# A change to a kernel

A Trainium2 kernel in raw Bass. Each change is traced through the code before it is run; then its result is given, and at the end why.

## The inputs

From the reference program:

~~~python
D_MODEL = 1024
BATCH = 1
SEQ = 4096
DEPTH = 1
DEC_BATCH = 8
DEC_SEQ = 16
PAST_LEN = 1024
CHUNK = 64
PLE_DIM = 256
H_A = 8
DK = 64
DV = 64
W_A = H_A * DV
QKV_A = 2 * H_A * DK + H_A * DV
CONV_W = 4
H_B = 8
D_B = 64
W_B = H_B * D_B
LEFT_CHUNKS = 8
BAND_PAST = LEFT_CHUNKS * CHUNK
MAX_REL = 128
N_REL = 2 * MAX_REL + 1
D_MIX = W_A + W_B
SPLIT_SIZES = (QKV_A, H_A, H_A, W_A, W_B, W_B, W_B, W_B)
D_PROJ = sum(SPLIT_SIZES)
EPS = 1e-6
kernel_name = 'hybrid_gdn_chunkband_streaming_step'
_drawn_inputs = setup_inputs
def setup_inputs(seed: int = 0) -> dict:
    key = jax.random.key(seed)
    ks = jax.random.split(key, 24)
    f32 = jnp.float32
    def nrm(k, shape, s):
        return jax.random.normal(k, shape, f32) * s
    wc = min(BAND_PAST, PAST_LEN)
    dt = jnp.exp(jax.random.uniform(ks[12], (DEPTH, H_A), f32, math.log(1e-3), math.log(1e-1)))
    return {
        'x_prompt': nrm(ks[0], (BATCH, SEQ, D_MODEL), 1.0),
        'x_sample': nrm(ks[1], (DEC_BATCH, DEC_SEQ, D_MODEL), 1.0),
        'state_conv': nrm(ks[2], (DEPTH, DEC_BATCH, CONV_W - 1, QKV_A), 1.0),
        'state_gdn': nrm(ks[3], (DEPTH, DEC_BATCH, H_A, DK, DV), 0.3),
        'cache_k': nrm(ks[4], (DEPTH, DEC_BATCH, wc, H_B, D_B), 1.0),
        'cache_v': nrm(ks[5], (DEPTH, DEC_BATCH, wc, H_B, D_B), 1.0),
        'p_prompt': nrm(ks[6], (DEPTH, BATCH, SEQ, PLE_DIM), 1.0),
        'p_sample': nrm(ks[7], (DEPTH, DEC_BATCH, DEC_SEQ, PLE_DIM), 1.0),
        'ln_g': 1.0 + nrm(ks[8], (DEPTH, D_MODEL), 0.05),
        'w_in': nrm(ks[9], (DEPTH, D_MODEL, D_PROJ), D_MODEL ** -0.5),
        'conv_w': nrm(ks[10], (DEPTH, CONV_W, QKV_A), CONV_W ** -0.5),
        'a_log': jnp.log(jax.random.uniform(ks[11], (DEPTH, H_A), f32, 1.0, 16.0)),
        'dt_bias': dt + jnp.log(-jnp.expm1(-dt)),
        'gdn_norm_g': 1.0 + nrm(ks[13], (DEPTH, DV), 0.05),
        'q_norm_g': 1.0 + nrm(ks[14], (DEPTH, D_B), 0.05),
        'k_norm_g': 1.0 + nrm(ks[15], (DEPTH, D_B), 0.05),
        'rel_bias': nrm(ks[16], (DEPTH, H_B, N_REL), 0.5),
        'w_out': nrm(ks[17], (DEPTH, D_MIX, D_MODEL), D_MIX ** -0.5),
        'w_ple_proj': nrm(ks[18], (DEPTH, PLE_DIM, D_MODEL), PLE_DIM ** -0.5),
        'ple_norm_g': 1.0 + nrm(ks[19], (DEPTH, D_MODEL), 0.05),
        'w_ple_gate': nrm(ks[20], (DEPTH, D_MODEL, D_MODEL), D_MODEL ** -0.5),
    }
def setup_inputs(seed=0):
    import zlib
    import numpy as np
    out = dict(_drawn_inputs(seed))
    spreads = {}
    factors = {'cache_k': 2.782,
     'gdn_norm_g': 3.034,
     'q_norm_g': 8.0,
     'rel_bias': 5.279,
     'ple_norm_g': 3.501}
    for name, (base, spread) in spreads.items():
        noise = np.random.default_rng([zlib.crc32(name.encode()), seed]).standard_normal(out[name].shape)
        drawn = base * np.exp(spread * noise) if base else spread * noise
        out[name] = jnp.asarray(drawn.astype(out[name].dtype))
    for name, factor in factors.items():
        out[name] = (out[name] * factor).astype(out[name].dtype)
    return out
~~~

## The kernel

This version passes the check below. Parts that the changes do not touch are left out, as marked.

~~~python
from contextlib import ExitStack
import concourse.bass as bass
import numpy as np
from concourse import mybir
F32 = mybir.dt.float32
F32R = mybir.dt.float32r
ACT = mybir.ActivationFunctionType
ALU = mybir.AluOpType
AX = mybir.AxisListType
P = 128
EPS = 1e-6
class Phase:
# ... lines 13 to 15 left out
    def sb(self, name, shape, dt=F32):
        return self.stack.enter_context(self.nc.sbuf_tensor(name, shape, dt))
    def ps(self, name, shape, dt=F32):
        return self.stack.enter_context(self.nc.psum_tensor(name, shape, dt))
    def sem(self, name):
        self.sems.append(self.nc.alloc_semaphore(name=name))
        return self.sems[-1]
# ... lines 23 to 28 left out
    for sem, value in regs:
# ... lines 30 to 39 left out
def matmul3(nc, out, x_hi, x_lo, w_hi, w_lo, first, last):
    nc.tensor.matmul(out, x_hi, w_hi, start=first, stop=False)
    nc.tensor.matmul(out, x_hi, w_lo, start=False, stop=False)
    return nc.tensor.matmul(out, x_lo, w_hi, start=False, stop=last)
# ... lines 44 to 47 left out
def weight_hi(e, k, stages, hi, there, hi_ok):
    e.wait_ge(there[k], 16)
    e.activation(hi[k], stages[k % len(stages)], ACT.Copy).then_inc(hi_ok, 1)
def weight_lo(v, k, stages, hi, lo, hi_ok, lo_ok):
    v.wait_ge(hi_ok, k + 1)
    v.tensor_tensor(lo[k], stages[k % len(stages)], hi[k].bitcast(F32), ALU.subtract).then_inc(lo_ok, 1)
def project_a(nc, d, s):
    D, KT, QKV = s.D, s.D // P, s.QKV
    TILES = s.SEQ // P + 1
    BLOCKS = s.SEQ // (2 * P)
# ... lines 58 to 79 stand in the diff
        kq = [ph.sb(f"a_kq{i}", [P, 512]) for i in range(2)]
        qsq = ph.sb("a_qsq", [P, PAIRS, N])
# ... lines 82 to 87 stand in the diff
        var = ph.sb("a_var", [P, 2])
        rstd = ph.sb("a_rstd", [P, 2])
        neg_half = ph.sb("a_neg_half", [P, 2])
        dt_b = ph.sb("a_dt", [2 * HA, 1])
        alog = ph.sb("a_alog", [2 * HA, 1])
# ... lines 93 to 106 stand in the diff
        rated = ph.sem("a_rated")
        w_in = [ph.sem(f"a_w_in{i}") for i in range(SLOTS)]
# ... lines 109 to 117 left out
        full_ok = ph.sem("a_full_ok")
        hi_ok = ph.sem("a_hi_ok")
        lo_ok = ph.sem("a_lo_ok")
        grp_ok = ph.sem("a_grp_ok")
        evac = ph.sem("a_evac")
        halo_in = ph.sem("a_halo_in")
        halo_ok = ph.sem("a_halo_ok")
        conv = ph.sem("a_conv")
        silu = ph.sem("a_silu")
        kq_ps = ph.sem("a_kq_ps")
        kq_ok = ph.sem("a_kq_ok")
        kq_out = [ph.sem(f"a_kq_out{i}") for i in range(2)]
        qsq_ok = ph.sem("a_qsq_ok")
        rows_ps = ph.sem("a_rows_ps")
        rows_ok = ph.sem("a_rows_ok")
        rows_out = ph.sem("a_rows_out")
        ab_ok = ph.sem("a_ab_ok")
        ab_v = ph.sem("a_ab_v")
        ab_s = ph.sem("a_ab_s")
        spilled = [ph.sem(f"a_spilled{i}") for i in range(2)]
# ... lines 138 to 147 stand in the diff
                eng.wait_ge(w_lo_g, upto // 2)
        def lo_part(eng, m, done):
            k, a, b = PIECES[m]
            eng.wait_ge(w_hi_ok, m + 1)
            eng.tensor_tensor(w_lo[:, k, a:b], stage[m % SLOTS][:, 0:b - a], w_hi[:, k, a:b].bitcast(F32),
                              ALU.subtract).then_inc(done, 1)
        block = stack.enter_context(nc.Block())
        @block.sync
        def _(sp):
# ... lines 157 to 167 stand in the diff
                e = f % 2
                for c2 in range(2):
                    there = d.kq[4 * b + f // 2 * 2 + c2, e * PAIRS:(e + 1) * PAIRS]
                    sp.dma_start(there.rearrange("a x j i -> j (a x) i"),
                                 kq[e][c2 * C:(c2 + 1) * C, :].rearrange("j (a i) -> j a i", a=2 * PAIRS)).then_inc(kq_out[e], 16)
            def store_rows(b):
                sp.wait_ge(rows_ok, b + 1)
                for p in range(PAIRS):
                    sp.dma_start(d.ssqT[p::PAIRS, b * N:(b + 1) * N], ssq_rows[32 * p:32 * p + 2, :])\
                        .then_inc(rows_out, 16)
# ... lines 178 to 189 stand in the diff
            load_x(1)
            for m, (k, a, b) in enumerate(PIECES):
# ... lines 192 to 197 stand in the diff
                            sp.dma_start(taps[:, j, :], d.conv_w[j, :].rearrange("(g p) -> p g", p=P)).then_inc(consts, 16)
                        sp.wait_ge(cleared, 2)
                        sp.dma_start(dt_b[0:HA, :], d.dt_bias.rearrange("(h o) -> h o", o=1)).then_inc(consts, 16)
                        sp.dma_start(alog[0:HA, :], d.a_log.rearrange("(h o) -> h o", o=1)).then_inc(consts, 16)
                if m == 16:
                    load_x(2)
                    spill(0)
# ... lines 205 to 239 stand in the diff
            pool.memset(neg_half[:, :], -0.5).then_inc(filled, 1)
            pool.memset(pair_ones[:, :], 0.0).then_inc(filled, 1)
# ... lines 242 to 247 left out
            def norm(t):
                a = t % 2
                pool.wait_ge(ssq_ok, t + 1)
                pool.tensor_scalar(var[:, a:a + 1], ssq[:, a:a + 1], 1.0 / D, EPS, ALU.mult, ALU.add).then_inc(var_ok, 1)
                pool.wait_ge(var_ok, t + 1)
                pool.tensor_tensor(rstd[:, a:a + 1], var[:, a:a + 1], neg_half[:, a:a + 1], ALU.pow).then_inc(rstd_ok, 1)
            def halos(b, g):
                n = G * b + g
                x = raw[n % RING]
                if n >= RING:
                    pool.wait_ge(conv, TAPS * (n - RING + 1))
                if b:
                    pool.wait_ge(halo_ok, n - G + 1)
                pool.tensor_copy(x[:, 0:HALO], halo[:, g, :]).then_inc(halo_in, 1)
                pool.wait_ge(halo_in, n + 1)
                pool.wait_ge(evac, n + 1)
                pool.tensor_copy(halo[:, g, :], x[:, N:]).then_inc(halo_ok, 1)
            def query_squares(b):
                x = act[b % 2][:, 0:PAIRS, :]
                pool.wait_ge(silu, G * b + PAIRS)
                if b:
                    pool.wait_ge(rows_ps, b)
                pool.tensor_tensor(qsq[:, :, :], x, x, ALU.mult).then_inc(qsq_ok, 1)
            norm(0)
            norm(1)
            for i in range(HALVES // 2):
                lo_part(pool, 2 * i + 1, w_lo_g)
            for b in range(BLOCKS):
                ahead = list(tiles_of(b + 1))
                for g in range(G):
# ... lines 278 to 287 stand in the diff
        def _(e):
            def square(t):
                e.wait_ge(x_in[t % 2], 16 * (t // 2 + 1))
                if t:
                    e.wait_ge(ssq_ok, t)
                e.activation(squares[:, :], x_raw[t % 2][:, :], ACT.Square, accum_out=ssq[:, t % 2:t % 2 + 1]).then_inc(ssq_ok, 1)
            def scale(t):
# ... lines 295 to 306 stand in the diff
                e.activation(w_hi[:, k, a:b], stage[m % SLOTS][:, 0:b - a], ACT.Copy).then_inc(w_hi_ok, 1)
            def conv_silu(b, g):
                e.wait_ge(conv, TAPS * (G * b + g + 1))
                e.activation(act[b % 2][:, g, :], act[b % 2][:, g, :], ACT.Silu).then_inc(silu, 1)
            def take_kq(b, f):
                n = 4 * b + f
                e.wait_ge(kq_ps, n + 1)
                if n >= 2:
                    e.wait_ge(kq_out[f % 2], 32 * (n // 2))
                e.activation(kq[f % 2][:, :], psK[:, :], ACT.Copy).then_inc(kq_ok, 1)
            def take_rows(b):
                e.wait_ge(rows_ps, b + 1)
                if b:
                    e.wait_ge(rows_out, 16 * PAIRS * b)
                e.activation(ssq_rows[:, :], psAB[:, N:], ACT.Copy).then_inc(rows_ok, 1)
            square(0)
            square(1)
            scale(0)
            hi_part(0)
            hi_part(1)
            scale(1)
            for m in range(2, HALVES):
                hi_part(m)
                if m == 4:
                    split_hi(0)
                if m == 8:
# ... lines 333 to 362 stand in the diff
                            square(ahead[0])
                        if g == 1:
                            scale(ahead[0])
                        if g == 4:
                            split_hi(ahead[0])
                    if len(ahead) > 1:
                        if g == 5:
                            square(ahead[1])
                        if g == 6:
# ... lines 372 to 384 stand in the diff
            def transposes(t):
                pe.wait_ge(scaled, t + 1)
                if t:
                    pe.wait_ge(full_ok, t)
                for k in range(KT):
                    last = nc.tensor.transpose(psT[:, k * P:(k + 1) * P], x_raw[t % 2][:, k * P:(k + 1) * P], ident[:, :])
                last.then_inc(xT_ps, 1)
            def product(out, cols, b, n, first):
                for k in range(KT):
                    if first is not None:
                        weights_ready(pe, first + k + 1)
# ... lines 396 to 401 stand in the diff
                pe.wait_ge(silu, G * b + 2 * PAIRS)
                if n:
                    pe.wait_ge(kq_ok, n)
                rows_e = slice(f % 2 * C, (f % 2 + 1) * C)
                for p in range(PAIRS):
                    for c2 in range(2):
                        at = slice(a * P + c2 * C, a * P + (c2 + 1) * C)
                        last = nc.tensor.matmul(psK[c2 * C:(c2 + 1) * C, p * 2 * C:(p + 1) * 2 * C], x[rows_e, PAIRS + p, at],
                                                x[rows_e, p:p + PAIRS + 1:PAIRS, at], start=True, stop=True)
# ... lines 411 to 442 stand in the diff
            v.memset(alog[:, :], 0.0).then_inc(cleared, 1)
            v.memset(gate[:, :], 1.0).then_inc(cleared, 1)
            v.memset(gate_s[:, :], 1.0).then_inc(cleared, 1)
            v.wait_ge(cleared, 4)
            v.memset(gate[:, 0:N:C], 0.0).then_inc(cleared, 1)
            v.memset(gate_s[:, 0:N:s.DECT], 0.0).then_inc(cleared, 1)
            v.wait_ge(cleared, 6)
            v.wait_ge(ln_in, 16)
            def full(t):
                v.wait_ge(xT_ps, t + 1)
# ... lines 453 to 464 stand in the diff
                x = raw[n % RING]
                v.wait_ge(evac, n + 1)
                v.wait_ge(halo_in, n + 1)
                if b >= 2 and g == 0:
                    v.wait_ge(stored[b % 2], 16 * (b // 2))
                    v.wait_ge(kq_ps, 4 * (b - 1))
                    v.wait_ge(qsq_ok, b - 1)
                out = act[b % 2][:, g, :]
                done = TAPS * n
                v.tensor_scalar(out, x[:, 0:N], taps[:, 0, g:g + 1], None, ALU.mult).then_inc(conv, 1)
# ... lines 475 to 507 stand in the diff
                    full(0)
                if i == 3:
                    split_lo(0)
                if i == 4:
                    full(1)
                if i == 5:
                    split_lo(1)
            v.wait_ge(consts, 16 * (TAPS + 2))
            v.wait_ge(rated, 1)
            for b in range(BLOCKS):
                ahead = list(tiles_of(b + 1))
                if b == 1:
                    v.wait_ge(w_lo_g, HALVES)
                for g in range(G):
# ... lines 522 to 537 stand in the diff
QKS = 3
def column_parts(j, first, last):
    cuts = (first, COLS_A, last) if first == 0 else (first, last)
    return [(a, min(b, j)) for a, b in zip(cuts, cuts[1:]) if a < j]
def solve_plan(units, own, budget):
    C = 64
    HALF = C // 2
    def row_cost(j, first, last, per, fixed):
        return sum(2 * ((c1 - c0) * (C - 1 - j) * per + fixed) for c0, c1 in column_parts(j, first, last))
    def column_cost(j):
        return row_cost(j, 0, HALF, 1 / 960, 0.17) + (0.7 if j == 1 or j % COPIED == 0 else 0.0)
    v, g, e, sp = [], [], [], []
# ... lines 550 to 561 left out
    for n in range(GROUPS):
# ... lines 563 to 571 left out
        for m in range(8):
            sp += [("sqk", n, m)]
            ahead = 8 * n + m - 1 + QKS
# ... lines 575 to 612 left out
    when, at, left = {}, {k: 0 for k in lists}, {k: 0.0 for k in lists}
    for u in range(-own, units + 200):
        late = u >= units
        for k, todo in lists.items():
            left[k] = 1e9 if late else min(left[k], 0.0) + budget(k, u)
            own_steps = {y for y, _ in todo}
            while at[k] < len(todo) and left[k] > 0:
                step, cost = todo[at[k]]
# ... lines 621 to 630 left out
def project_b(nc, d, s):
    D, KT = s.D, s.D // P
    TILES = s.SEQ // P + 1
# ... lines 634 to 637 left out
    C, HA = s.DV, s.HA
    CHUNKS = (TILES - 1) * P // C
    CC = CHUNKS // GROUPS
    LEAD, XBUFS, BANKS, STAGES, PRE, FILL, LAG = 2, 2, 5, 2, 4, 6, 3
# ... lines 642 to 666 left out
    with ExitStack() as stack:
        ph = Phase(nc, stack)
        w_hi = [ph.sb(f"b_w_hi{i}", [P, KT, W], F32R) for i in range(3)]
        w_lo = [ph.sb(f"b_w_lo{i}", [P, KT, W], F32R) for i in range(3)]
        stage = [ph.sb(f"b_stage{i}", [P, W]) for i in range(STAGES)]
        x_full = [ph.sb(f"b_x_full{i}", [P, KT, P]) for i in range(2)]
        xT_hi = [ph.sb(f"b_xT_hi{i}", [P, KT, P], F32R) for i in range(XBUFS)]
        xT_lo = [ph.sb(f"b_xT_lo{i}", [P, KT, P], F32R) for i in range(XBUFS)]
        ROWS = 3
# ... lines 676 to 688 left out
        decays = ph.sb("b_decays", [P, 2, C])
# ... lines 690 to 699 left out
        w_in = [ph.sem(f"b_w_in{i}") for i in range(STAGES)]
# ... lines 701 to 703 left out
        hi_ok = ph.sem("b_hi_ok")
# ... lines 705 to 713 left out
        stored = [ph.sem(f"b_stored{i}") for i in range(ROWS)]
# ... lines 715 to 739 left out
        def out_free(eng, u):
            if u >= ROWS:
                eng.wait_ge(stored[u % ROWS], 16 * (u // ROWS))
# ... lines 743 to 752 left out
        def recurrence(eng, counter, tmp, n, j, first, last, made, col=None):
            N, U = matrices(n)
# ... lines 755 to 757 left out
            if col is not None:
                if j == 1 or j % COPIED == 0:
                    block = slice(j // COPIED * COPIED, (j // COPIED + 1) * COPIED)
                    eng.tensor_copy(col[:, :, :], N[:, :, block].rearrange("p i j -> p j i")).then_inc(counter, 1)
# ... lines 762 to 775 left out
            for x, (c0, c1) in enumerate(parts):
                eng.wait_ge(counter, made["mult", x])
                eng.tensor_tensor(U[:, c0:c1, j + 1:], U[:, c0:c1, j + 1:], views[x], ALU.add).then_inc(counter, 1)
# ... lines 779 to 784 left out
        def _(sp):
            def load_x(n):
                if n >= 2:
                    sp.wait_ge(lo_ok, n - 1)
                sp.dma_start(x_full[n % 2][:, :, :], d.xT[visits[n][0]]).then_inc(x_in[n % 2], 16)
            def load_w(seg, k):
# ... lines 791 to 793 left out
                there, ok, count = staged(seg, k)
                at = FIRST + seg * W
                sp.dma_start(there, d.w_in[k * P:(k + 1) * P, at:at + W]).then_inc(ok, 16)
            def store(u):
                n, seg = units[u]
                if u in gains:
                    sp.wait_ge(gained, gains.index(u) + 1)
                elif u < HEADS:
                    sp.wait_ge(normed, u + 1)
                else:
                    sp.wait_ge(taken, u - HEADS + 1)
                t = visits[n][0]
                sp.dma_start(d.rows_b[t * P:(t + 1) * P, seg * W:(seg + 1) * W], rows[u % ROWS][:, :])\
                    .then_inc(stored[u % ROWS], 16)
            def solve(u):
                for step in plan["sp"].get(u, ()):
                    kind, n, m = (step + (0, 0))[:3]
# ... lines 811 to 841 left out
                    else:
                        sp.wait_ge(v_beta, n + 1)
                        sp.wait_ge(g_beta, 2 * (n + 1))
                        U = matrices(n)[1]
# ... lines 846 to 878 left out
        def _(pool):
# ... lines 880 to 884 left out
            def solve(u):
                for step in plan["g"].get(u, ()):
                    kind, n, x = (step + (0, 0))[:3]
                    N, U = matrices(n)
# ... lines 889 to 940 left out
        def _(e):
            def weight(seg, k):
                there, ok, count = staged(seg, k)
# ... lines 944 to 947 left out
            def split_hi(n):
                e.wait_ge(x_in[n % 2], 16 * (n // 2 + 1))
                if n >= XBUFS:
                    e.wait_ge(prod, ends[n - XBUFS] + 1)
                e.activation(xT_hi[n % XBUFS][:, :, :], x_full[n % 2][:, :, :], ACT.Copy).then_inc(hi_ok, 1)
            def solve(u):
                for step in plan["e"].get(u, ()):
                    kind, n, x = (step + (0, 0))[:3]
# ... lines 956 to 966 left out
                    else:
                        N, U = matrices(n)
# ... lines 969 to 1022 left out
        def _(v):
# ... lines 1024 to 1028 left out
            def split_lo(n):
                v.wait_ge(hi_ok, n + 1)
                v.tensor_tensor(xT_lo[n % XBUFS][:, :, :], x_full[n % 2][:, :, :], xT_hi[n % XBUFS][:, :, :].bitcast(F32),
                                ALU.subtract).then_inc(lo_ok, 1)
            def solve(u):
                for step in plan["v"].get(u, ()):
                    kind, n, x = (step + (0, 0))[:3]
                    N, U = matrices(n)
# ... lines 1037 to 1112 left out
    G, TAPS, HALO = s.QKV // P, s.CONVW, s.CONVW - 1
# ... lines 1114 to 1117 left out
        ph = Phase(nc, stack)
        xs = ph.sb("c_xs", [P, G, NS, HALO + TS])
        fresh = ph.sb("c_fresh", [P, G, P])
        last = ph.sb("c_last", [P, G, HALO])
# ... lines 1122 to 1135 left out
        conv = ph.sem("c_conv")
        silu = ph.sem("c_silu")
        rows_ps = ph.sem("c_rows_ps")
        rows_ok = ph.sem("c_rows_ok")
        stored = ph.sem("c_stored")
# ... lines 1141 to 1210 left out
    def next(self):
        return self.plus(1)
# ... lines 1213 to 1220 left out
    ok = j <= i
# ... lines 1222 to 1228 left out
    H, C = s.HA, s.DV
# ... lines 1230 to 1235 left out
        ph = Phase(nc, stack)
# ... lines 1237 to 1254 left out
        S = some("S", [P, PAIRS, C], 2)
# ... lines 1256 to 1305 left out
        stored = [ph.sem(f"d_stored{i}") for i in range(2)]
# ... lines 1307 to 1341 left out
            def store(t):
                sp.wait_ge(g_out, t + 1)
                sp.dma_start(d.mixed[t * P:(t + 1) * P, 0:W], out[t % 2][:, :]).then_inc(stored[t % 2], 16)
# ... lines 1345 to 1594 left out
    H, C = s.HA, s.DV
# ... lines 1596 to 1615 left out
        ph = Phase(nc, stack)
# ... lines 1617 to 1631 left out
        KT, QT, KS, QS = (ph.sb(f"e_{k}", [P, PAIRS, P]) for k in ("KT", "QT", "KS", "QS"))
# ... lines 1633 to 1636 left out
        S = ph.sb("e_S", [P, PAIRS, NS, P])
# ... lines 1638 to 1648 left out
        stored = ph.sem("e_stored")
# ... lines 1650 to 1721 left out
            def transposes(bank, src):
                for p in range(PAIRS):
                    last = nc.tensor.transpose(ps[bank][:, p * P:(p + 1) * P], src(p), ident[:, :])
                last.then_inc(t_ok, 1)
# ... lines 1726 to 1911 left out
    H, N = s.HB, s.NREL
    with ExitStack() as stack:
        ph = Phase(nc, stack)
        ext = ph.sb("r_ext", [H, s.EXT])
        loaded, filled, stored = ph.sem("r_loaded"), ph.sem("r_filled"), ph.sem("r_stored")
# ... lines 1917 to 1932 left out
def attend(nc, d, s):
    NT = s.SEQ // P
    H, C = s.HB, s.DB
    PAIRS, W = H // 2, H * C
    BACK = s.BAND // P
    KEYS = s.BAND + P
# ... lines 1939 to 1943 left out
        ph = Phase(nc, stack)
        KT = ph.sb("f_KT", [P, PAIRS, s.SEQ])
# ... lines 1946 to 1950 left out
        neg = [ph.sb(f"f_neg{i}", [P, KEYS]) for i in range(2)]
# ... lines 1952 to 1988 left out
        stored = [ph.sem(f"f_stored{i}") for i in range(2)]
# ... lines 1990 to 2022 left out
            def store(a):
                sp.wait_ge(out_ok, a.t + 1)
                sp.dma_start(d.mixed[slice(a.t * P, (a.t + 1) * P), W:2 * W], out[a.b][:, :]).then_inc(stored[a.b], 16)
# ... lines 2026 to 2259 left out
def attend_sample(nc, d, s):
    NS, TS = s.DECB, s.DECT
    H, C = s.HB, s.DB
    PAIRS, W = H // 2, H * C
    KT, KEYS = s.BAND // P, s.BAND + TS
# ... lines 2265 to 2269 left out
        ph = Phase(nc, stack)
# ... lines 2271 to 2284 left out
        neg, prob = ph.sb("g_neg", [P, KEYS]), ph.sb("g_prob", [P, KEYS])
# ... lines 2286 to 2288 left out
        own = ph.sb("g_own", [P, H])
# ... lines 2290 to 2309 left out
        stored = ph.sem("g_stored")
# ... lines 2311 to 2510 left out
def combine(nc, d, s):
    D, KT = s.D, s.D // P
# ... lines 2513 to 2515 left out
    TILES = s.SEQ // P + 1
    BANK = 512
    HALVES = D // BANK
    WEIGHTS = PT + MT + KT
# ... lines 2520 to 2522 left out
        ph = Phase(nc, stack)
        w_hi = ph.sb("h_w_hi", [P, WEIGHTS, D], F32R)
        w_lo = ph.sb("h_w_lo", [P, WEIGHTS, D], F32R)
# ... lines 2526 to 2545 left out
        psG = ph.ps("h_psG", [P, D])
        consts = ph.sem("h_consts")
        filled = ph.sem("h_filled")
        w_in = [ph.sem(f"h_w_in{k}") for k in range(WEIGHTS)]
# ... lines 2550 to 2561 left out
        stored = [ph.sem(f"h_stored{i}") for i in range(2)]
# ... lines 2563 to 2666 left out
            def product(ps, hi, lo, first_k, kt, done, each_half):
                for n in range(HALVES):
                    for k in range(kt):
                        last = matmul3(nc, ps[:, half(n)], hi[:, k, :], lo[:, k, :], w_hi[:, first_k + k, half(n)],
                                       w_lo[:, first_k + k, half(n)], k == 0, k == kt - 1)
                    if each_half or n == HALVES - 1:
                        last.then_inc(done, 1)
# ... lines 2674 to 2777 left out
    d.x_p, d.x_s = x_prompt[0], x_sample.rearrange("b t c -> (b t) c")
    d.ln_g, d.w_in, d.conv_w, d.a_log, d.dt_bias = ln_g[0], w_in[0], conv_w[0], a_log[0], dt_bias[0]
# ... lines 2780 to 2790 left out
        return nc.dram_tensor(name, shape, F32, kind="Internal").ap()
    T = s.SEQ + P
    d.qkvT = scratch("qkvT", [s.QKV, T])
    d.gcT = scratch("gcT", [s.HA, T])
    d.betaT = scratch("betaT", [s.HA, T])
# ... lines 2796 to 2803 left out
    d.rawT_s = scratch("rawT_s", [s.QKV, P])
    d.mixed = scratch("mixed", [T, 2 * s.HB * s.DB])
    d.xT = scratch("xT", [T // P + 1, P, s.D // P, P])
# ... lines 2807 to 2821 left out
    _, s.SEQ, s.D = inputs["x_prompt"].shape
    s.DECB, s.DECT, _ = inputs["x_sample"].shape
    _, s.CONVW, s.QKV = inputs["conv_w"].shape
    s.HA = inputs["a_log"].shape[1]
# ... lines 2826 to 2849 left out
~~~

## The check

Each version is built for the chip and then run in the instruction-level simulator with its race detector on. The run must end, and the outputs must be finite and agree with the reference within bounds. A version can fail by a data race, a semaphore race, a deadlock, NaN or inf, wrong values, a read of memory that it has not written, or a refusal by the build. The simulator fills memory that was never written with NaN and refuses most reads of bytes that still belong to an earlier tile.

## Change 1, to the kernel above

~~~diff
--- before.py
+++ after.py
@@ -58,22 +58,28 @@
     G = QKV // P
     HA, N, HALO, TAPS = s.HA, 2 * P, s.CONVW - 1, s.CONVW
     C = s.DV
-    WCOLS = QKV + 2 * HA
+    PARTS, PCOLS, ROWS_S = 4, 32, 3
+    MIDDLE = BLOCKS // 2
+    SAMPLE = 2 * MIDDLE + 2
+    order = list(range(SAMPLE)) + [TILES - 1] + list(range(SAMPLE, TILES - 1))
+    sets = list(range(MIDDLE + 1)) + [None] + list(range(MIDDLE + 1, BLOCKS))
     PAIRS = HA // 2
     RING, SLOTS = 6, 7
-    CUTS = [0, 3 * P, 6 * P, 9 * P, WCOLS]
+    CUTS = [0, 3 * P, 6 * P, 9 * P, QKV]
     PIECES = [(k, CUTS[i], CUTS[i + 1]) for i in range(4) for k in range(KT)]
     WIDEST = max(b - a for k, a, b in PIECES)
     HALVES = len(PIECES) // 2
     with ExitStack() as stack:
         ph = Phase(nc, stack)
-        w_hi = ph.sb("a_w_hi", [P, KT, WCOLS], F32R)
-        w_lo = ph.sb("a_w_lo", [P, KT, WCOLS], F32R)
+        w_hi = ph.sb("a_w_hi", [P, KT, QKV], F32R)
+        w_lo = ph.sb("a_w_lo", [P, KT, QKV], F32R)
         x_raw = [ph.sb(f"a_x{i}", [P, D]) for i in range(2)]
         squares = ph.sb("a_squares", [P, D], mybir.dt.bfloat16)
         x_full = [ph.sb(f"a_x_full{i}", [P, KT, P]) for i in range(2)]
-        xT_hi = [ph.sb(f"a_xT_hi{i}", [P, KT, N], F32R) for i in range(2)]
-        xT_lo = [ph.sb(f"a_xT_lo{i}", [P, KT, N], F32R) for i in range(2)]
+        room = [N + P if b == MIDDLE % 2 else N for b in range(2)]
+        xT_hi = [ph.sb(f"a_xT_hi{i}", [P, KT, room[i]], F32R) for i in range(2)]
+        xT_lo = [ph.sb(f"a_xT_lo{i}", [P, KT, room[i]], F32R) for i in range(2)]
+        raw_s = [ph.sb(f"a_raw_s{i}", [P, P]) for i in range(ROWS_S)]
         raw = [ph.sb(f"a_raw{i}", [P, HALO + N]) for i in range(RING)]
         halo = ph.sb("a_halo", [P, G, HALO])
         act = [ph.sb(f"a_act{i}", [P, G, N]) for i in range(2)]
@@ -82,6 +88,7 @@
         ssq_rows = ph.sb("a_ssq_rows", [P, N])
         pair_ones = ph.sb("a_pair_ones", [P, 32])
         taps = ph.sb("a_taps", [P, TAPS, G])
+        w_ab = ph.sb("a_w_ab", [P, KT, PCOLS])
         lnT = ph.sb("a_lnT", [P, KT])
         ident = ph.sb("a_ident", [P, P])
         ssq = ph.sb("a_ssq", [P, 2])
@@ -93,14 +100,18 @@
         rate = ph.sb("a_rate", [2 * HA, 1])
         gate = ph.sb("a_gate", [2 * HA, N])
         gate_s = ph.sb("a_gate_s", [2 * HA, N])
-        xa, na, u, en, w, ln_w, c, sp_, gc, beta = (ph.sb(f"a_{k}", [2 * HA, N]) for k in (
-            "xa", "na", "u", "en", "w", "ln_w", "c", "softplus", "gc", "beta"))
+        xa, na, u, en, ln_w, sp_, gc, beta = (ph.sb(f"a_{k}", [2 * HA, N]) for k in (
+            "xa", "na", "u", "en", "ln_w", "softplus", "gc", "beta"))
+        w, c = na, u
         nx, rx, g_, bden = sp_, c, ln_w, w
         psT = ph.ps("a_psT", [P, KT * P])
         psG = [ph.ps(f"a_psG{i}", [P, 512]) for i in range(4)]
         psAB = ph.ps("a_psAB", [P, 512])
         psK = ph.ps("a_psK", [P, 512])
         ln_in = ph.sem("a_ln_in")
+        w_ab_in = ph.sem("a_w_ab_in")
+        evac_s = ph.sem("a_evac_s")
+        rows_s = [ph.sem(f"a_rows_s{i}") for i in range(ROWS_S)]
         consts = ph.sem("a_consts")
         filled = ph.sem("a_filled")
         cleared = ph.sem("a_cleared")
@@ -138,10 +149,34 @@
         stored = [ph.sem(f"a_stored{i}") for i in range(2)]
         ab_stored = ph.sem("a_ab_stored")
         last_rows = ph.sem("a_last_rows")
-        V_AB, S_AB = 11, 3
+        V_AB, S_AB = 10 + PARTS, 3
         stage = [act[1][:, :, :].rearrange("p g n -> p (g n)")[:, i * WIDEST:(i + 1) * WIDEST] for i in range(SLOTS)]
         def tiles_of(b):
-            return range(2 * b, min(2 * b + 2, TILES))
+            if b == BLOCKS:
+                return range(0)
+            first = 2 * b + (1 if b > MIDDLE else 0)
+            return range(first, first + (3 if b == MIDDLE else 2))
+        def place(t):
+            b = next(b for b in range(BLOCKS) if t in tiles_of(b))
+            return b, t - tiles_of(b)[0]
+        def ab_done(q):
+            before = sum(len(sets_tiles(x)) for x in range(q + 1))
+            return before
+        def sets_tiles(q):
+            return [SAMPLE] if sets[q] is None else [t for t in tiles_of(sets[q]) if t != SAMPLE]
+        gate_steps = {(b, g): [] for b in range(BLOCKS) for g in range(G)}
+        for q, b in enumerate(sets):
+            at, own = (MIDDLE, (9, 10, 11, 12, 13, 14, 15)) if b is None else (b, (0, 1, 2, 3, 4, 5, 6)) if b == MIDDLE else \
+                (b, (4, 5, 6, 7, 8, 9, 10)) if b == MIDDLE + 1 else (b, (5, 6, 7, 8, 9, 10, 11)) if b == 0 else \
+                (b, (0, 1, 3, 4, 6, 7, 8))
+            for kind, g in zip(("sum", "neg", "exp", "plus", "ln", "scan", "beta"), own):
+                gate_steps[at + g // G, g % G].append((kind, q))
+        product_at = {(0, 2): [0, 1], (MIDDLE, 8): [SAMPLE]}
+        for b in range(1, BLOCKS):
+            for x, t in enumerate(t for t in tiles_of(b) if t != SAMPLE):
+                product_at[(b - 1, (9, 11)[x]) if b != MIDDLE + 1 else (b, 1 + x)] = [t]
+        def stores_of(upto):
+            return sum(32 if b is None else 64 for b in sets[:upto])
         def weights_ready(eng, upto):
             eng.wait_ge(w_lo_v, (upto + 1) // 2)
             if upto > 1:
@@ -157,11 +192,11 @@
             def load_x(t):
                 if t >= 2:
                     sp.wait_ge(xT_ps, t - 1)
-                src = d.x_p[t * P:(t + 1) * P, :] if t < TILES - 1 else d.x_s
+                src = d.x_p[order[t] * P:(order[t] + 1) * P, :] if t != SAMPLE else d.x_s
                 sp.dma_start(x_raw[t % 2][:, :], src).then_inc(x_in[t % 2], 16)
             def spill(t):
                 sp.wait_ge(full_ok, t + 1)
-                sp.dma_start(d.xT[t], x_full[t % 2][:, :, :]).then_inc(spilled[t % 2], 16)
+                sp.dma_start(d.xT[order[t]], x_full[t % 2][:, :, :]).then_inc(spilled[t % 2], 16)
             def store_kq(b, f):
                 n = 4 * b + f
                 sp.wait_ge(kq_ok, n + 1)
@@ -178,12 +213,20 @@
             def store(b):
                 sp.wait_ge(silu, G * (b + 1))
                 sp.dma_start(d.qkvB[b], act[b % 2][:, :, :]).then_inc(stored[b % 2], 16)
-                sp.wait_ge(ab_v, V_AB * (b + 1))
-                n = N // C
+            def store_s(g):
+                sp.wait_ge(evac_s, g + 1)
+                sp.dma_start(d.rawT_s[g * P:(g + 1) * P, :], raw_s[g % ROWS_S][:, :]).then_inc(rows_s[g % ROWS_S], 16)
+            def store_gates(q):
+                sp.wait_ge(ab_v, V_AB * (q + 1))
+                b, n, ok = sets[q], N // C, ab_stored
+                if b is None:
+                    sp.dma_start(d.gcT[:, s.SEQ:], gc[0:HA, 0:P]).then_inc(ok, 16)
+                    sp.dma_start(d.betaT[:, s.SEQ:], beta[HA:2 * HA, 0:P]).then_inc(ok, 16)
+                    return
                 for x, there in ((gc[0:HA, :], d.gcC), (beta[HA:2 * HA, :], d.betaC)):
                     for e in range(2):
                         sp.dma_start(there[n * b:n * (b + 1), e * PAIRS:(e + 1) * PAIRS].rearrange("n h i -> h n i"),
-                                     x[e::2, :].rearrange("h (n i) -> h n i", n=n)).then_inc(ab_stored, 16)
+                                     x[e::2, :].rearrange("h (n i) -> h n i", n=n)).then_inc(ok, 16)
             load_x(0)
             with nc.allow_non_contiguous_dma(reason="small per-channel constants, once"):
                 sp.dma_start(lnT[:, :], d.ln_g.rearrange("(k p) -> p k", p=P)).then_inc(ln_in, 16)
@@ -192,6 +235,8 @@
                 if m >= SLOTS:
                     weights_ready(sp, m - SLOTS + 1)
                 sp.dma_start(stage[m % SLOTS][:, 0:b - a], d.w_in[k * P:(k + 1) * P, a:b]).then_inc(w_in[m % SLOTS], 16)
+                if m == 12:
+                    sp.dma_start(w_ab[:, :, :], d.w_in[:, QKV:QKV + PCOLS].rearrange("(k p) c -> p k c", p=P)).then_inc(w_ab_in, 16)
                 if m == 5:
                     with nc.allow_non_contiguous_dma(reason="small per-channel constants, once"):
                         for j in range(TAPS):
@@ -205,35 +250,42 @@
                 if m == 20:
                     load_x(3)
                     spill(1)
-            for b in range(BLOCKS + 1):
+            for b in range(BLOCKS):
                 if b:
                     for f in range(4):
                         store_kq(b - 1, f)
-                for t in tiles_of(b + 1):
+                        if b == MIDDLE:
+                            store_s(f)
+                for x, t in enumerate(tiles_of(b + 1)):
                     if t + 2 < TILES:
                         load_x(t + 2)
                     spill(t)
-                    if b and t % 2 == 0:
+                    if b == MIDDLE:
+                        for g in (range(4, 8), range(8, G))[x]:
+                            store_s(g)
+                    if b and x == 1:
                         store_rows(b - 1)
-                if b == BLOCKS:
+                    if b == MIDDLE + 1 and x == 0:
+                        store_gates(sets.index(None))
+                if b == BLOCKS - 1:
                     store_rows(b - 1)
-                else:
-                    store(b)
+                store_gates(sets.index(b))
+                store(b)
+            for f in range(4):
+                store_kq(BLOCKS - 1, f)
+            store_rows(BLOCKS - 1)
             with nc.allow_non_contiguous_dma(reason="three columns, once"):
                 sp.wait_ge(halo_ok, G * BLOCKS)
                 sp.dma_start(d.lastT.rearrange("(g p) t -> p g t", p=P), halo[:, :, :]).then_inc(last_rows, 16)
-            sp.wait_ge(evac, G * (BLOCKS + 1))
-            sp.dma_start(d.rawT_s.rearrange("(g p) t -> p g t", p=P), act[0][:, :, 0:P]).then_inc(last_rows, 16)
-            sp.wait_ge(ab_v, V_AB * (BLOCKS + 1))
-            sp.dma_start(d.gcT[:, s.SEQ:], gc[0:HA, 0:P]).then_inc(ab_stored, 16)
-            sp.dma_start(d.betaT[:, s.SEQ:], beta[HA:2 * HA, 0:P]).then_inc(ab_stored, 16)
             for i in range(2):
                 sp.wait_ge(stored[i], 16 * (BLOCKS // 2))
                 sp.wait_ge(kq_out[i], 32 * 2 * BLOCKS)
                 sp.wait_ge(spilled[i], 16 * ((TILES + 1 - i) // 2))
             sp.wait_ge(rows_out, 16 * PAIRS * BLOCKS)
-            sp.wait_ge(ab_stored, 64 * BLOCKS + 32)
-            sp.wait_ge(last_rows, 32)
+            sp.wait_ge(ab_stored, stores_of(len(sets)))
+            sp.wait_ge(last_rows, 16)
+            for i in range(ROWS_S):
+                sp.wait_ge(rows_s[i], 16 * (G // ROWS_S))
         @block.gpsimd
         def _(pool):
             identity(pool, ident, filled)
@@ -278,10 +330,12 @@
                     halos(b, g)
                     if b == 0 and g < HALVES // 2:
                         lo_part(pool, HALVES + 2 * g + 1, w_lo_g)
-                    if g == 0:
+                    if g == 0 and ahead:
                         norm(ahead[0])
                     if g == 5 and len(ahead) > 1:
                         norm(ahead[1])
+                    if g == 8 and len(ahead) > 2:
+                        norm(ahead[2])
                     if g == 8:
                         query_squares(b)
         @block.scalar
@@ -295,12 +349,11 @@
                 e.wait_ge(rstd_ok, t + 1)
                 e.activation(x_raw[t % 2][:, :], x_raw[t % 2][:, :], ACT.Copy, scale=rstd[:, t % 2:t % 2 + 1]).then_inc(scaled, 1)
             def split_hi(t):
-                b, a = t // 2, t % 2
+                b, a = place(t)
                 e.wait_ge(full_ok, t + 1)
                 if b >= 2:
                     e.wait_ge(grp_ok, G * (b - 1))
-                    e.wait_ge(ab_ok, b - 1)
-                e.activation(xT_hi[b % 2][:, :, a * P:(a + 1) * P], x_full[a][:, :, :], ACT.Copy).then_inc(hi_ok, 1)
+                e.activation(xT_hi[b % 2][:, :, a * P:(a + 1) * P], x_full[t % 2][:, :, :], ACT.Copy).then_inc(hi_ok, 1)
             def hi_part(m):
                 k, a, b = PIECES[m]
                 e.wait_ge(w_in[m % SLOTS], 16 * (m // SLOTS + 1))
@@ -333,30 +386,36 @@
                     split_hi(1)
             e.wait_ge(consts, 16 * (TAPS + 2))
             e.activation(rate[:, :], alog[:, :], ACT.Exp).then_inc(rated, 1)
-            for b in range(BLOCKS + 1):
+            def gates(kind, q):
+                at, n = V_AB * q + PARTS, N if sets[q] is not None else P
+                if kind == "exp":
+                    e.wait_ge(ab_v, at + 2)
+                    e.activation(u[:, :], na[:, :], ACT.Exp).then_inc(ab_s, 1)
+                    e.activation(en[:, :], xa[:, :], ACT.Exp, scale=-1.0).then_inc(ab_s, 1)
+                elif kind == "ln":
+                    e.wait_ge(ab_v, at + 3)
+                    e.activation(ln_w[:, :], w[:, :], ACT.Ln).then_inc(ab_s, 1)
+            for b in range(BLOCKS):
                 ahead = list(tiles_of(b + 1))
                 for g in range(G):
                     n = G * b + g
                     e.wait_ge(grp_ok, n + 1)
-                    if b == BLOCKS:
-                        if g == 0:
-                            e.wait_ge(stored[0], 16 * (BLOCKS // 2))
-                            e.wait_ge(kq_ps, 4 * (BLOCKS - 1))
-                            e.wait_ge(qsq_ok, BLOCKS - 1)
-                        e.activation(act[0][:, g, 0:P], psG[g % 4][:, 0:P], ACT.Copy).then_inc(evac, 1)
-                    else:
-                        if n >= RING:
-                            e.wait_ge(conv, TAPS * (n - RING + 1))
-                            e.wait_ge(halo_ok, n - RING + 1)
-                        e.activation(raw[n % RING][:, HALO:], psG[g % 4][:, 0:N], ACT.Copy).then_inc(evac, 1)
-                        if g >= 1:
-                            conv_silu(b, g - 1)
+                    if b == MIDDLE:
+                        if g >= ROWS_S:
+                            e.wait_ge(rows_s[g % ROWS_S], 16 * (g // ROWS_S))
+                        e.activation(raw_s[g % ROWS_S][:, :], psG[g % 4][:, N:N + P], ACT.Copy).then_inc(evac_s, 1)
+                    if n >= RING:
+                        e.wait_ge(conv, TAPS * (n - RING + 1))
+                        e.wait_ge(halo_ok, n - RING + 1)
+                    e.activation(raw[n % RING][:, HALO:], psG[g % 4][:, 0:N], ACT.Copy).then_inc(evac, 1)
+                    if g >= 1:
+                        conv_silu(b, g - 1)
                     if b == 0 and g < HALVES // 2:
                         hi_part(HALVES + 2 * g)
                         hi_part(HALVES + 2 * g + 1)
                     if b and g < 4:
                         take_kq(b - 1, g)
-                    if b and g == 7:
+                    if b and g == 8:
                         take_rows(b - 1)
                     if ahead:
                         if g == 0:
@@ -372,13 +431,19 @@
                             scale(ahead[1])
                         if g == 9:
                             split_hi(ahead[1])
-                if b < BLOCKS:
-                    conv_silu(b, G - 1)
-                e.wait_ge(ab_v, V_AB * b + 3)
-                e.activation(u[:, :], na[:, :], ACT.Exp).then_inc(ab_s, 1)
-                e.activation(en[:, :], xa[:, :], ACT.Exp, scale=-1.0).then_inc(ab_s, 1)
-                e.wait_ge(ab_v, V_AB * b + 4)
-                e.activation(ln_w[:, :], w[:, :], ACT.Ln).then_inc(ab_s, 1)
+                    if len(ahead) > 2:
+                        if g == 7:
+                            square(ahead[2])
+                        if g == 9:
+                            scale(ahead[2])
+                        if g == 11:
+                            split_hi(ahead[2])
+                    for step in gate_steps[b, g]:
+                        gates(*step)
+                conv_silu(b, G - 1)
+            for f in range(4):
+                take_kq(BLOCKS - 1, f)
+            take_rows(BLOCKS - 1)
         @block.tensor
         def _(pe):
             pe.wait_ge(filled, 7)
@@ -396,6 +461,22 @@
                     last = matmul3(nc, out, w_hi[:, k, cols], w_lo[:, k, cols], xT_hi[b % 2][:, k, 0:n],
                                    xT_lo[b % 2][:, k, 0:n], k == 0, k == KT - 1)
                 return last
+            def gate_product(t):
+                b, a = place(t)
+                q = sets.index(None) if t == SAMPLE else sets.index(b)
+                at = slice(0, P) if t == SAMPLE else slice(a * P, (a + 1) * P)
+                pe.wait_ge(full_ok, t + 1)
+                if t == 0:
+                    pe.wait_ge(w_ab_in, 16)
+                if q:
+                    pe.wait_ge(ab_v, V_AB * (q - 1) + PARTS)
+                if b >= 2:
+                    pe.wait_ge(rows_ok, b if t == SAMPLE else b - 1)
+                for k0 in range(0, KT, PARTS):
+                    for x in range(PARTS):
+                        last = nc.tensor.matmul(psAB[PCOLS * x:PCOLS * (x + 1), at], w_ab[:, k0 + x, :], x_full[t % 2][:, k0 + x, :],
+                                                start=k0 == 0, stop=k0 + PARTS == KT)
+                last.then_inc(ab_ok, 1)
             def keys_queries(b, f):
                 a, x = f // 2, act[b % 2]
                 n = 4 * b + f
@@ -411,32 +492,41 @@
                 last.then_inc(kq_ps, 1)
             def query_sums(b):
                 pe.wait_ge(qsq_ok, b + 1)
-                pe.wait_ge(ab_v, V_AB * b + 1)
+                q = sets.index(min(b + 1, BLOCKS - 1))
+                pe.wait_ge(ab_v, V_AB * q + PARTS)
                 for p in range(PAIRS):
                     last = nc.tensor.matmul(psAB[32 * p:32 * (p + 1), N:], pair_ones[:, :], qsq[:, p, :], start=True, stop=True)
                 last.then_inc(rows_ps, 1)
             transposes(0)
             transposes(1)
-            for b in range(BLOCKS + 1):
+            for b in range(BLOCKS):
                 own, ahead = tiles_of(b), list(tiles_of(b + 1))
                 n = P * len(own)
                 pe.wait_ge(lo_ok, own[-1] + 1)
                 for g in range(G):
                     if G * b + g >= 4:
                         pe.wait_ge(evac, G * b + g - 3)
+                        if b == MIDDLE and g >= 4:
+                            pe.wait_ge(evac_s, g - 3)
+                        elif b == MIDDLE + 1 and g < 4:
+                            pe.wait_ge(evac_s, G + g - 3)
                     first = KT * (g // 3) if b == 0 and g % 3 == 0 else None
                     product(psG[g % 4][:, 0:n], slice(g * P, (g + 1) * P), b, n, first).then_inc(grp_ok, 1)
                     if b and g < 4:
                         keys_queries(b - 1, g)
-                    if b and g == 5:
+                    if b and g == 7:
                         query_sums(b - 1)
                     if g == 3 and ahead:
                         transposes(ahead[0])
                     if g == 8 and len(ahead) > 1:
                         transposes(ahead[1])
-                if b:
-                    pe.wait_ge(rows_ok, b)
-                product(psAB[0:2 * HA, 0:n], slice(QKV, WCOLS), b, n, None).then_inc(ab_ok, 1)
+                    if g == 10 and len(ahead) > 2:
+                        transposes(ahead[2])
+                    for t in product_at.get((b, g), ()):
+                        gate_product(t)
+            for f in range(4):
+                keys_queries(BLOCKS - 1, f)
+            query_sums(BLOCKS - 1)
         @block.vector
         def _(v):
             v.memset(dt_b[:, :], 0.0).then_inc(cleared, 1)
@@ -453,12 +543,13 @@
                 if t >= 2:
                     v.wait_ge(spilled[t % 2], 16 * (t // 2))
                     v.wait_ge(lo_ok, t - 1)
+                    v.wait_ge(ab_ok, t - 1)
                 v.tensor_tensor(x_full[t % 2][:, :, :], psT[:, :].rearrange("p (k n) -> p k n", k=KT),
                                 lnT[:, :].unsqueeze(2).to_broadcast([P, KT, P]), ALU.mult).then_inc(full_ok, 1)
             def split_lo(t):
-                b, a = t // 2, t % 2
+                b, a = place(t)
                 v.wait_ge(hi_ok, t + 1)
-                v.tensor_tensor(xT_lo[b % 2][:, :, a * P:(a + 1) * P], x_full[a][:, :, :],
+                v.tensor_tensor(xT_lo[b % 2][:, :, a * P:(a + 1) * P], x_full[t % 2][:, :, :],
                                 xT_hi[b % 2][:, :, a * P:(a + 1) * P].bitcast(F32), ALU.subtract).then_inc(lo_ok, 1)
             def convolve(b, g):
                 n = G * b + g
@@ -475,33 +566,45 @@
                 for j in range(1, TAPS):
                     v.wait_ge(conv, done + j)
                     v.scalar_tensor_tensor(out, x[:, j:j + N], taps[:, j, g:g + 1], out, ALU.mult, ALU.add).then_inc(conv, 1)
-            def decays(b, gates):
-                at = V_AB * b
-                n = P * len(tiles_of(b))
-                v.wait_ge(ab_ok, b + 1)
-                v.tensor_scalar(xa[:, 0:n], psAB[0:2 * HA, 0:n], dt_b[:, :], None, ALU.add).then_inc(ab_v, 1)
-                v.wait_ge(ab_v, at + 1)
-                v.tensor_scalar(nx[:, :], xa[:, :], -1.0, None, ALU.mult).then_inc(ab_v, 1)
-                v.wait_ge(ab_v, at + 2)
-                v.tensor_tensor(na[:, :], xa[:, :], nx[:, :], ALU.min).then_inc(ab_v, 1)
-                v.wait_ge(ab_s, S_AB * b + 1)
-                v.tensor_scalar(w[:, :], u[:, :], 1.0, None, ALU.add).then_inc(ab_v, 1)
-                v.wait_ge(ab_v, at + 4)
-                v.scalar_tensor_tensor(c[:, :], w[:, :], -1.0, u[:, :], ALU.add, ALU.subtract).then_inc(ab_v, 1)
-                v.wait_ge(ab_v, at + 5)
-                v.wait_ge(ab_s, S_AB * b + 3)
-                v.tensor_tensor(sp_[:, :], ln_w[:, :], c[:, :], ALU.subtract).then_inc(ab_v, 1)
-                v.wait_ge(ab_v, at + 6)
-                v.scalar_tensor_tensor(rx[:, :], xa[:, :], 0.0, sp_[:, :], ALU.max, ALU.add).then_inc(ab_v, 1)
-                v.wait_ge(ab_v, at + 7)
-                v.tensor_scalar(g_[:, :], rx[:, :], rate[:, :], -1.0, ALU.mult, ALU.mult).then_inc(ab_v, 1)
-                v.wait_ge(ab_v, at + 8)
-                if b:
-                    v.wait_ge(ab_stored, 64 * b)
-                v.tensor_tensor_scan(gc[:, :], gates[:, :], g_[:, :], 0.0, ALU.mult, ALU.add).then_inc(ab_v, 1)
-                v.tensor_scalar(bden[:, :], en[:, :], 1.0, None, ALU.add).then_inc(ab_v, 1)
-                v.wait_ge(ab_v, at + 10)
-                v.reciprocal(beta[:, :], bden[:, :]).then_inc(ab_v, 1)
+            def gates(kind, q):
+                at = V_AB * q + PARTS - 1
+                n, sample = (P, True) if sets[q] is None else (N, False)
+                if kind == "sum":
+                    v.wait_ge(ab_ok, ab_done(q))
+                    if q:
+                        v.wait_ge(ab_v, V_AB * q)
+                        v.wait_ge(ab_s, S_AB * q)
+                    v.tensor_scalar(xa[:, 0:n], psAB[0:2 * HA, 0:n], dt_b[:, :], None, ALU.add).then_inc(ab_v, 1)
+                    for x in range(1, PARTS):
+                        v.wait_ge(ab_v, V_AB * q + x)
+                        v.tensor_tensor(xa[:, 0:n], xa[:, 0:n], psAB[PCOLS * x:PCOLS * x + 2 * HA, 0:n], ALU.add).then_inc(ab_v, 1)
+                elif kind == "neg":
+                    v.wait_ge(ab_v, at + 1)
+                    v.tensor_scalar(nx[:, :], xa[:, :], -1.0, None, ALU.mult).then_inc(ab_v, 1)
+                    v.wait_ge(ab_v, at + 2)
+                    v.tensor_tensor(na[:, :], xa[:, :], nx[:, :], ALU.min).then_inc(ab_v, 1)
+                elif kind == "plus":
+                    v.wait_ge(ab_s, S_AB * q + 1)
+                    v.tensor_scalar(w[:, :], u[:, :], 1.0, None, ALU.add).then_inc(ab_v, 1)
+                    v.wait_ge(ab_v, at + 4)
+                    v.scalar_tensor_tensor(c[:, :], w[:, :], -1.0, u[:, :], ALU.add, ALU.subtract).then_inc(ab_v, 1)
+                elif kind == "scan":
+                    v.wait_ge(ab_v, at + 5)
+                    v.wait_ge(ab_s, S_AB * q + 3)
+                    v.tensor_tensor(sp_[:, :], ln_w[:, :], c[:, :], ALU.subtract).then_inc(ab_v, 1)
+                    v.wait_ge(ab_v, at + 6)
+                    v.scalar_tensor_tensor(rx[:, :], xa[:, :], 0.0, sp_[:, :], ALU.max, ALU.add).then_inc(ab_v, 1)
+                    v.wait_ge(ab_v, at + 7)
+                    v.tensor_scalar(g_[:, :], rx[:, :], rate[:, :], -1.0, ALU.mult, ALU.mult).then_inc(ab_v, 1)
+                    v.wait_ge(ab_v, at + 8)
+                    if q:
+                        v.wait_ge(ab_stored, stores_of(q))
+                    v.tensor_tensor_scan(gc[:, :], (gate_s if sample else gate)[:, :], g_[:, :], 0.0, ALU.mult, ALU.add)\
+                        .then_inc(ab_v, 1)
+                elif kind == "beta":
+                    v.tensor_scalar(bden[:, :], en[:, :], 1.0, None, ALU.add).then_inc(ab_v, 1)
+                    v.wait_ge(ab_v, at + 10)
+                    v.reciprocal(beta[:, :], bden[:, :]).then_inc(ab_v, 1)
             for i in range(HALVES // 2):
                 lo_part(v, 2 * i, w_lo_v)
                 if i == 2:
@@ -522,16 +625,20 @@
                     convolve(b, g)
                     if b == 0 and g < HALVES // 2:
                         lo_part(v, HALVES + 2 * g, w_lo_v)
-                    if g == 3:
+                    if g == 3 and ahead:
                         full(ahead[0])
-                    if g == 4:
+                    if g == 4 and ahead:
                         split_lo(ahead[0])
                     if g == 8 and len(ahead) > 1:
                         full(ahead[1])
                     if g == 9 and len(ahead) > 1:
                         split_lo(ahead[1])
-                decays(b, gate)
-            decays(BLOCKS, gate_s)
+                    if g == 10 and len(ahead) > 2:
+                        full(ahead[2])
+                    if g == 11 and len(ahead) > 2:
+                        split_lo(ahead[2])
+                    for step in gate_steps[b, g]:
+                        gates(*step)
 GROUPS = 4
 COLS_A = 8
 COPIED = 8
~~~

### Trace

1. Hunks in order.
 - Sizes and orders: `MIDDLE`, `SAMPLE`, `order`, `sets`; weights cut to `QKV` columns; `xT_hi/lo` get `room`; new `raw_s`, `w_ab`.
 - `w, c = na, u` replace two tiles; new semaphores `w_ab_in`, `evac_s`, `rows_s`.
 - `V_AB` = 14; helpers `tiles_of`, `place`, `gate_steps`, `product_at`, `stores_of`.
 - sync: reordered loads and spills, `store_s`, `store_gates`, new tail.
 - gpsimd: third norm. scalar: `split_hi` loses its `ab_ok` wait, sample evacuation into `raw_s`, gates in pieces, `take_rows` at g 8.
 - tensor: `gate_product` into four quadrants of `psAB`, extra `evac_s` waits, `query_sums` at g 7.
 - vector: `full` waits `ab_ok`; `decays` becomes `gates`.

2. Numbers. SEQ 4096 gives TILES 33, BLOCKS 16, G 12, KT 8, N 256, MIDDLE 8, SAMPLE 18. `tiles_of(7)` = 14,15; (8) = 16,17,18; (9) = 19,20; (15) = 31,32; (16) is empty. `order[18]` = 32, `order[19]` = 18, `order[32]` = 31, so x rows and `d.xT` slots agree. `sets` has 17 entries with None at index 9.

3. Does SBUF hold it? Bytes per partition: weights 98304, x_raw 8192, squares 2048, x_full 8192, xT 40960, raw_s 1536, raw 6216, halo 144, act 24576, kq 4096, qsq 4096, ssq_rows 1024, pair_ones 128, taps 192, w_ab 1024, lnT 32, ident 512, seven small tiles 44, gate pair 2048, eight gate rows 8192. The sum is 211556. Padding each tile to 32 bytes adds roughly 300. Against about 208 KiB it fits by about 1.1 KB, if nothing unseen is live. PSUM: psT two banks, psG four, psAB and psK: eight.

4. Block assignment correction. The loop uses tiles 14,15 for block 7, so tiles 16, 17 and 18 are prepared during loop trip b=7, as `ahead`. Tile 18: square at ACT (7,7), norm on pool (7,8), scale (7,9), transpose PE (7,10), full (7,10), split_hi and split_lo (7,11). `load_x(18)` needs `xT_ps` 17, met at PE (7,3). `full(18)` needs spill(16) (16*9), `lo_ok` 17, and `ab_ok` 17, given by the product of tile 16 at PE (7,9). All come earlier. `place(18)` = (8,2), columns 256:384 in `xT[0]`, whose room is 384.

5. Are x_full reads by the gate matmuls protected? `full(t)` waits `ab_ok` t-1. full(2) at (0,3) needs product 0 at (0,2). full(19) at (8,3) needs 18, product(17) at (7,11). full(20) at (8,8) needs 19, product(18) at PE (8,8), issued after transposes(20). That product waits `rows_ok` 8, from take_rows(7) at ACT (8,8), fed by PE (8,7). No cycle. full(21) at (9,3) needs product(19) at (9,1).

6. `gate_product` legality and values. fp32 operands, K=128, M=32, moving 128 columns, output quadrant x accumulating k=x and x+4. The groups interleave within one bank but sit in different quadrants; the Trainium skill's PSUM page says a first matmul clears bits over bank × written quadrants, so they do not disturb each other. A second tile's clear leaves data of the first intact. `w_ab` loads columns 1536:1568, inside D_PROJ; rows 16:32 of each quadrant go unused. PE waits `w_ab_in` 16.

7. The sums: `xa` at partition 0 plus `psAB[PCOLS * x:...]` from quadrant x. One PSUM tensor input and one SBUF input; the skill's vector page restricts start quadrants only for two SBUF inputs. Waits V_AB*q+x separate the in-place adds.

8. `ab_v` counts per set: sum 4, neg 5-6, plus 7-8, scan 9-12, beta 13-14. ACT exp waits +6, ln waits +7; vector waits of at=+3: 4, 5, 7, 8, 9, 10, 11, 13. Each names its producer. Aliases: `w`=na is written after `ab_s` +1 (exp read it); `c`=u is written in place elementwise after w; rx into u waits for sp_; bden into na follows `ab_s` +3, so Ln has read it. The next set's sum waits V_AB*q and S_AB*q, covering xa, na and beta.

9. `ab_done`: 2 for set 0, 18 for set 8, 19 for None, 21 for set 9's index 10. These match product order 0..32. The None pieces fall at (8,9), (8,10), (8,11), (9,0), (9,1), (9,2), (9,3); block 9's own start at (9,4). No overlap. The sample fills only 128 columns of xa; the rest is finite from earlier.

10. psAB bank conflicts. Product against the previous sum: wait V_AB*(q-1)+4. Product of block B at (B-1,9) against take_rows(B-2): `rows_ok` B-1, exact. Sample: `rows_ok` 8; block 9: also 8. `query_sums(b-1)` at (b,7) waits sum of set index(b); the final one waits index 16. take_rows follows `rows_ps`, so it never meets an earlier sum.

11. Is the last `query_sums(15)` ordered after take_rows(14)? No product stands at (15,9), so no direct `rows_ok` 15 wait. `keys_queries(15, 3)` waits `kq_ok` 63, so take_kq(15,2) finished; that waited `kq_out[0]` 32*31, which needs store_kq(15,0), which sync issues after store_rows(14) waited `rows_ok` 15. Ordered by semaphores.

12. Sample evacuation. PE at (8,g≥4) waits `evac_s` g-3; at (9,0) it waits 9, the count for g=8 in the same bank. ACT waits `rows_s[g%3]` 16*(g//3) before reuse. Sync issues store_s(0..3), then 4..7 after spill(19), then 8..11 after spill(20). ACT at (8,7) needs store_s(4), behind full(19) at (8,3); ACT at (8,11) needs store_s(8), behind full(20) at (8,8), which hangs on ACT (8,8). No loop. Each `rows_s` ends at 64 = 16*4.

13. Gate stores. scan(None) at (9,2) waits 576, store_gates(8) at sync's trip 8 end, after store_s(11) from ACT (8,11). scan of set 10 at (9,9) waits 608, issued after beta at (9,3) and spill(21). The final total is 16*64+32. `spilled` ends 16*17 and 16*16, `last_rows` 16. Matching.

14. `split_hi` without `ab_ok`: psAB no longer reads xT, so `grp_ok` suffices. Tile 21's write to xT[0] waits `grp_ok` 108, block 8 complete. Staging: WIDEST 384, seven slots 2688 ≤ 3072 columns.

15. Forecast. No fault found. The riskiest new access is the last `query_sums` write into psAB beside take_rows(14), closed by `e.wait_ge(kq_out[f % 2], 32 * (n // 2))` behind sync's `rows_ok` wait. Residual doubt lies in the thin SBUF margin and the shifted-quadrant adds. A pass is expected.

Verdict before the run: it passes the check (chance of passing: 84 in 100).

### Result

The version passed the check. It also gave the right result on a Trainium2 chip.

## Why change 1 passed

A near version failed with a data race:

~~~text
PsumBankConflict: PSUM bank conflict (core 0): Activation READ(a_psAB) and the earlier PE WRITE(a_psAB) both use PSUM bank 6, partitions 0-31, and nothing orders them: the earlier instruction is PE instruction #3125 and engine Activation is only synchronized with PE instructions through #3112.
Prior Instruction I-7345 :  PE Matmult out=[dt.float32@a_psAB_set:[[512, 32], [1, 128]]] in=[dt.float32@a_x_full0_set+512:[[1024, 128], [1, 128]], dt.float32@a_w_ab_set+128:[[256, 128], [1, 32]]] start_tensor_calc=False stop_tensor_calc=True tile_size=(128, 32) tile_position=(0, 0) 
[cut]
~~~

From that version to this one:

~~~diff
--- before.py
+++ after.py
@@ -472,5 +472,5 @@
                     pe.wait_ge(ab_v, V_AB * (q - 1) + PARTS)
                 if b >= 2:
-                    pe.wait_ge(rows_ok, b - 1)
+                    pe.wait_ge(rows_ok, b if t == SAMPLE else b - 1)
                 for k0 in range(0, KT, PARTS):
                     for x in range(PARTS):
~~~

The version passes because every access to the one bank of `psAB` is handed between engines by a semaphore. The easiest place to break is the sample tile's product. `product_at` puts `gate_product(18)` at (8, 8). PE has issued `query_sums(7)` at (8, 7), and ACT copies those sums out in `take_rows(7)`, also at (8, 8). That copy reads `psAB[:, N:]`, while the product writes columns 0:128. The columns are disjoint, but the Trainium skill's PSUM page forbids two engines in the same bank and quadrant at once, whatever the columns.

`place(18)` gives b = 8. The near version waited `rows_ok` b - 1 = 7, which is `take_rows(6)`. That suits a product of block B issued at (B-1, 9), but tile 18's product runs inside block 8 itself.

The message fits: an Activation read and a PE write of `a_psAB` in bank 6, partitions 0-31. The write has 128 columns, `a_x_full0_set+512` and `a_w_ab_set+128`, so it is the k = 4 matmul of an even tile. Tile 18 is the tile whose wait differs.

In this version `pe.wait_ge(rows_ok, b if t == SAMPLE else b - 1)` waits 8, which `take_rows(7)` supplies. Tiles 19 and 20 get 8 from b - 1 = 8, and block 10 waits 9, so each is exact.

The trace in hindsight. The forecast was right. Steps 5 and 10 decided it: the sample product at PE (8,8) waits `rows_ok` 8 from `take_rows(7)`, the exact order that the near version lacked. Step 15 named the last `query_sums` write as the riskiest access. Its order holds, but the near run broke at the sample product, which the trace had closed earlier. The pass settles the thin SBUF margin of step 3, about 1.1 KB by its own count. It also settles the adds of step 7 that read `psAB` from partitions 32, 64 and 96, and the chip run gave right values with them. Step 3 did rest on an estimate, the padding of roughly 300 bytes and nothing unseen being live, and the pass bears out only that the tiles fit.

To carry over. When one item of a pipelined loop is issued in a different block from its siblings, recompute each wait count that is derived from its block number. Check every other engine's access to the same PSUM bank and quadrant, even where the columns are disjoint.
